# A change to a kernel

A Trainium2 kernel in raw Bass. Each change is traced through the code before it is run; then its result is given, and at the end why.

## The inputs

From the reference program:

~~~python
D_MODEL = 1024
BATCH = 1
SEQ = 512
DEPTH = 2
SSM_GROUP = 16
N_GROUPS = D_MODEL // SSM_GROUP
SSM_STATE = 64
N_HEADS = 16
HEAD_DIM = D_MODEL // N_HEADS
ATTN_DIM = N_HEADS * HEAD_DIM
D_FF = 4 * D_MODEL
Q_BLOCK = 128
N_A_LAYERS = DEPTH // 2
N_B_LAYERS = DEPTH - N_A_LAYERS
RMS_EPS = 1e-6
DT_MIN = 1e-3
DT_MAX = 1e-1
DEPTH_2 = 1
MEM_LEN = 256
DIFF_HEADS = 8
DIFF_HEAD_DIM = 64
DIFF_V_DIM = 2 * DIFF_HEAD_DIM
DIFF_QK_WIDTH = DIFF_HEADS * 2 * DIFF_HEAD_DIM
DIFF_WIDTH = DIFF_HEADS * DIFF_V_DIM
CONV_WIDTH = D_MODEL
CONV_K = 3
MEM_HEADS = 4
MEM_HEAD_DIM = 256
MEM_WIDTH = MEM_HEADS * MEM_HEAD_DIM
N_BRANCH = 3
D_FF_2 = 4 * D_MODEL
NORM_EPS = 1e-6
MASK_VALUE = -1e30
SPLIT_SIZES = (DIFF_QK_WIDTH, DIFF_QK_WIDTH, DIFF_WIDTH, 3 * CONV_WIDTH, MEM_WIDTH, N_BRANCH * D_MODEL)
SPLIT_POINTS = tuple(int(v) for v in np.cumsum(SPLIT_SIZES)[:-1])
PROJ_WIDTH = int(sum(SPLIT_SIZES))
_drawn_inputs = setup_inputs
def setup_inputs(seed=0):
    out = dict(first_inputs(seed))
    for name, value in second_inputs(seed + 1).items():
        if name != "x":
            out[name + "_2"] = value
    return out
def setup_inputs(seed=0):
    import zlib
    import numpy as np
    out = dict(_drawn_inputs(seed))
    spreads = {}
    factors = {'ssm_a_re': 64.0,
     'norm_mem_g_2': 8.0,
     'q_norm_g_2': 6.577,
     'k_norm_g_2': 6.163,
     'lam_k1_2': 2.997,
     'lam_q2_2': 24.141,
     'lam_k2_2': 64.0,
     'subln_g_2': 11.855,
     'mq_norm_g_2': 8.0,
     'mk_norm_g_2': 8.0,
     'norm_mlp_g_2': 3.802}
    for name, (base, spread) in spreads.items():
        noise = np.random.default_rng([zlib.crc32(name.encode()), seed]).standard_normal(out[name].shape)
        drawn = base * np.exp(spread * noise) if base else spread * noise
        out[name] = __import__('jax').numpy.asarray(drawn.astype(out[name].dtype))
    for name, factor in factors.items():
        out[name] = (out[name] * factor).astype(out[name].dtype)
    return out
~~~

## The kernel

This version passes the check below. Parts that the changes do not touch are left out, as marked.

~~~python
import math
from contextlib import ExitStack
import numpy as np
import concourse.bass as bass
from concourse import mybir
F32 = mybir.dt.float32
F32R = mybir.dt.float32r
ACT = mybir.ActivationFunctionType
ALU = mybir.AluOpType
AX = mybir.AxisListType
P = 128
D = 1024
L = 512
KC = D // P
TB = L // P
DFF = 4 * D
QUARTERS = DFF // D
EPS = 1e-6
# ... lines 19 to 31 left out
DH = 8
MH = 4
ML = 256
MB = ML // P
STAGES = [("glu", 16)]
# ... lines 37 to 44 left out
FIRST, COUNT, NSLAB = {}, dict(STAGES), 0
for _n, _c in STAGES:
    FIRST[_n] = NSLAB
    NSLAB += _c
RAW = 4
MEM_SLABS, MEM_PAIRS, MEM_ROWS = 16, 8, 4
# ... lines 51 to 55 left out
class Slab:
    def __init__(self, at, idx, it, body):
        self.at, self.idx, self.it, self.body = at, idx, it, body
    def done(self, d=0):
        n = self.at + d + 1
        return n if self.it is None else self.it * self.body + n
    def raw_full(self, d=0):
        n = 16 * ((self.at + d) // RAW + 1)
        return n if self.it is None else self.it * (16 * self.body // RAW) + n
    def chunk(self, per=1):
        n = self.idx // per
        return n if self.it is None else self.it * (self.body // per) + n
class Counts:
    def __init__(self):
        self.n, self.it, self.per = {}, None, {}
    def up(self, sem, by=1):
        self.n[sem] = self.n.get(sem, 0) + by
        return self.now(sem)
    def now(self, sem, d=0):
        n = self.n.get(sem, 0) + d
        return n if self.it is None or not self.per.get(sem) else self.it * self.per[sem] + n
def loop(eng, cnt, times, per):
    before = {s: cnt.n.get(s, 0) for s in per}
    with eng.Fori(0, times) as it:
        cnt.it, cnt.per = it, per
        yield it
        cnt.it, cnt.per = None, {}
# ... lines 83 to 85 left out
def slabs(eng, cnt, name, per, body=4, peel=0):
    first, count = FIRST[name], COUNT[name]
    if first + count == NSLAB:
        peel = count // body
    for s in range(min(peel * body, count)):
        yield Slab(first + s, s, None, 0)
    turns = count // body - peel
    if count % body or turns < 2:
        for s in range(peel * body, count):
            yield Slab(first + s, s, None, 0)
        return
    for it in loop(eng, cnt, turns, per):
        for s in range(body):
            yield Slab(first + peel * body + s, peel * body + s, it, body)
def two_blocks(nc, a):
    ctx = ExitStack()
    base = 16512
    KB = 1024
    def at(name, off, shape, dt=F32):
# ... lines 105 to 111 left out
    XH, XL = at("x_hi", P1 * KB, [KC, L], F32R), at("x_lo", (P1 + 16) * KB, [KC, L], F32R)
    AH, AL = at("a_hi", P2 * KB, [KC, L], F32R), at("a_lo", (P2 + 16) * KB, [KC, L], F32R)
    QH, QL = at("q_hi", P3 * KB, [KC, L], F32R), at("q_lo", (P3 + 16) * KB, [KC, L], F32R)
    KH, KL = at("k_hi", P4 * KB, [KC, L], F32R), at("k_lo", (P4 + 16) * KB, [KC, L], F32R)
    VH2, VL2 = at("v2_hi", P2 * KB, [TB, D], F32R), at("v2_lo", (P2 + 16) * KB, [TB, D], F32R)
# ... lines 117 to 131 left out
    MX = at("mem_x", P2 * KB, [KC, ML])
    KR, VR = at("mem_k_raw", (P2 + 8) * KB, [KC, ML]), at("mem_v_raw", (P2 + 16) * KB, [MB, D])
# ... lines 134 to 145 left out
    S = ss("ssm_s", G * NK * 4, [G, NK])
# ... lines 147 to 177 left out
    RB = sm("rms", [L])
    T, T2, SQ, ACC, PSQ = (sm(n, [L]) for n in ("t", "t2", "sq", "acc", "psq"))
    VAL = at("val", (P2 + 28) * KB, [L])
    ident = sm("ident", [P])
    onesd = sm("ones", [P])
# ... lines 183 to 206 left out
    with ctx:
        LIN = [pb("lin0"), pb("lin1")]
# ... lines 209 to 212 left out
        TRP = ctx.enter_context(nc.psum_tensor("tr", [P, 2 * 512], F32))
        TR = [TRP[:, 0:512], TRP[:, 512:1024], pb("tr2")]
        AUX = TR[2]
# ... lines 216 to 230 left out
        s_used, s_evac = sem("slab_used"), sem("slab_evac")
        s_x, s_hid = sem("x_ready"), sem("hid_ready")
        s_t, s_h = sem("t_ready"), sem("h_ready")
        s_step, s_astep, s_pstep = sem("dve_step"), sem("act_step"), sem("pool_step")
        s_in = [sem(f"in{i}") for i in range(7)]
        s_out = sem("out_written")
        s_ss, s_ms, s_v, s_rt = sem("sumsq_ready"), sem("meansq_ready"), sem("var_ready"), sem("root_ready")
        s_sig, s_sq, s_tp = sem("sig_ready"), sem("square_ready"), sem("transposed")
# ... lines 239 to 243 left out
        s_ph, s_pl, s_o, s_oh = sem("probs_hi"), sem("probs_lo"), sem("attn_out"), sem("attn_hi")
# ... lines 245 to 251 left out
        s_mg = sem("merged_ready")
        s_memin = sem("mem_in")
        s_cols, s_me, s_mex = sem("cols_in"), sem("mem_early_in"), sem("mem_scaled")
        s_mw = [sem(f"mem_w{i}") for i in range(RAW)]
        s_mu, s_mread, s_mst, s_kvr = sem("mem_slab_used"), sem("mem_pair_read"), sem("mem_stored"), sem("mem_kv_raw_in")
# ... lines 257 to 271 left out
        def _(sp):
# ... lines 273 to 308 left out
            def z_load(h):
                sp.wait_ge(s_zd[h], 16 * CH)
                sp.dma_start(ZB[:, h * KC // ZP:(h + 1) * KC // ZP, :],
                             a["z"][h * D // ZP:(h + 1) * D // ZP].rearrange("(n p) t -> p n t", p=P)).then_inc(s_zb[h], 16)
# ... lines 313 to 320 left out
            def loads(first, last):
                with sp.Fori(first // RAW, last // RAW) as it:
                    for s in range(RAW):
                        sp.wait_ge(s_lo, it * RAW + (s + 1 - RAW))
                        load(s, it * RAW + s, s_raw[s])
            def forget_rows(pair, par):
# ... lines 327 to 332 left out
                for r, (dst, src) in enumerate(((FQB, FPH), (FQB, FPL), (FKB, FNH), (FKB, FNL))):
                    sp.dma_start(dst[f + r:f + r + 1, par, :].bitcast(F32), src[h:h + 1, :].bitcast(F32)).then_inc(s_frow[par], 16)
# ... lines 335 to 352 left out
        def _(pe):
            c = Counts()
            def linear(sl, xh, xl, cols=L, mid=None, ready=None, mid_at=3):
                b = (sl.at) % 2
                pe.wait_ge(s_lo, sl.done())
                if sl.at >= 2:
                    pe.wait_ge(s_evac, sl.done(-2))
                out = LIN[b][:, 0:cols]
                for k in range(KC):
                    if ready is not None:
                        pe.wait_ge(s_x, ready(k))
                    if k == mid_at and mid is not None:
                        mid()
                    w = slice(k * P, (k + 1) * P)
                    nc.tensor.matmul(out, WH[:, b, w], xh[:, k, 0:cols], start=(k == 0), stop=False)
                    nc.tensor.matmul(out, WH[:, b, w], xl[:, k, 0:cols], start=False, stop=False)
                    last = nc.tensor.matmul(out, WL[:, b, w], xh[:, k, 0:cols], start=False, stop=(k == KC - 1))
                last.then_inc(s_used, 1)
            def mean_square(cols=L, wait=True):
                pe.wait_ge(s_ss, c.up(s_ss))
                nc.tensor.matmul(AUX[:, 0:cols], onesd[:], ACC[:, 0:cols], start=True, stop=True).then_inc(s_ms, 1)
# ... lines 374 to 454 left out
            def within(b):
                pe.wait_ge(s_mt[b % 2], 16 * CH * (b // 2 + 1))
                if WB[b] in MB_OF:
                    pe.wait_ge(s_mread, max(p for p in range(MEM_PAIRS) if MB_OF[p] is WB[b]) + 1)
# ... lines 459 to 501 left out
            stage("glu", QH, QL, ready=chunks(), mid=glu_wait, mid_at=4)
            def mlp(name):
                ready = chunks()
                hid0 = c.now(s_hid)
                buf = [(AH, AL), (QH, QL)]
                for part in ("up0", "up1", "down0", "up2", "down1", "up3", "down2", "down3"):
                    q = int(part[-1])
                    if part[:-1] == "up":
                        stage(f"{name}.{part}", XH, XL, L, ready, True)
                        ready = None
# ... lines 512 to 516 left out
            def to_keys(name, xh, xl, cols=L, blocks=TB, first=None, behind=None):
# ... lines 518 to 523 left out
                for sl in slabs(pe, c, name, {s_x: 4}, peel=1):
                    def mid():
# ... lines 526 to 532 left out
                def last_turn():
                    pe.wait_ge(s_evac, FIRST[name] + COUNT[name])
# ... lines 535 to 559 left out
            def causal_values(out, vh, vl, ph, pl, cols):
                for kb in range(TB):
# ... lines 562 to 564 left out
                    dst = out[:, kb * P:L]
# ... lines 566 to 568 left out
                last.then_inc(s_o, 1)
# ... lines 570 to 580 left out
            def probs_out(pair, par):
# ... lines 582 to 595 left out
                product(TB - 1, False).then_inc(s_o, 1)
            X0 = c.now(s_x)
            early = [Slab(FIRST["fox_o"] + i, i, None, 0) for i in range(2)]
            def fox_o_part(sl, chunks_of):
# ... lines 600 to 609 left out
                if chunks_of[-1] == KC - 1:
                    last.then_inc(s_used, 1)
# ... lines 612 to 617 left out
            for pair in range(HEADS // 2):
                more = pair + 1 < HEADS // 2
                nxt = qkv[3 * pair + 3:3 * pair + 6]
                if more:
                    linear(nxt[0], XH, XL)
# ... lines 623 to 629 left out
                if more:
                    linear(nxt[1], AH, AL, mid=lambda: probs_out(pair, 0), mid_at=5)
# ... lines 632 to 637 left out
                if more:
                    linear(nxt[2], AH, AL)
# ... lines 640 to 645 left out
            c.up(s_x, HEADS)
            for sl in early:
                fox_o_part(sl, range(KC - 1, KC))
            for i in range(2, COUNT["fox_o"]):
                linear(Slab(FIRST["fox_o"] + i, i, None, 0), QH, QL)
            mlp("mlp2")
            def final_mean_squares():
                pe.wait_ge(s_xcomb, 1)
                nc.tensor.matmul(AUX[:], onesd[:], SQ[:], start=True, stop=True).then_inc(s_ms, 1)
                nc.tensor.matmul(TR[1][:], onesd[:], ACC[:], start=True, stop=True).then_inc(s_ms, 1)
            def head_norm(name, ones, xh, xl, cols=L, group=1, ready=None, first=None, before_last=None):
                def means(i):
                    pe.wait_ge(s_sq, c.up(s_sq))
                    nc.tensor.matmul(AUX[:, 0:cols], ones[:], SQ[:, 0:cols],
                                     start=i % group == 0, stop=i % group == group - 1).then_inc(s_ms, 1)
                for i in range(COUNT[name]):
                    late = i == 1 and ready is not None
                    mid = first if i == 0 else final_mean_squares if late else (lambda: means(i - 1))
                    if before_last is not None and i == COUNT[name] - 1:
                        before_last()
                    linear(Slab(FIRST[name] + i, i, None, 0), xh, xl, cols, mid, None if i else ready)
                    if late:
                        means(0)
                return lambda: means(COUNT[name] - 1)
            def dif_scores(h, comp):
                rows = slice(HD * comp, HD * comp + HD)
                for bank in BANKS:
                    for i, qb in enumerate(bank):
                        n, q = (qb + 1) * P, slice(qb * P, (qb + 1) * P)
                        nc.tensor.matmul(CS[qb], QH[rows, h, q], KH[rows, h, 0:n], start=(i == 0), stop=False)
                        nc.tensor.matmul(CS[qb], QH[rows, h, q], KL[rows, h, 0:n], start=False, stop=False)
                        nc.tensor.matmul(CS[qb], QL[rows, h, q], KH[rows, h, 0:n], start=False, stop=False)
                for bank in BANKS:
                    for qb in bank:
                        last = nc.tensor.matmul(CS[qb][:, qb * P:(qb + 1) * P], identr[:], maskr[:], start=False, stop=(qb == bank[-1]))
                    last.then_inc(s_sc, 1)
            dif_x0 = c.now(s_x)
            def first_scores():
                pe.wait_ge(s_x, dif_x0 + 2 * KC + 1)
                dif_scores(0, 0)
            def second_scores():
                pe.wait_ge(s_e, c.up(s_e, TB))
                dif_scores(0, 1)
            tail = head_norm("dif_q", bo64, XH, XL, ready=chunks())
# ... lines 690 to 695 stand in the diff
                if h == 0:
                    pe.wait_ge(s_x, c.now(s_x))
                causal_transposes(D_E[0])
                pe.wait_ge(s_e, c.up(s_e, TB))
                if h + 1 < DH:
                    dif_scores(h + 1, 0)
                linear(Slab(FIRST["conv"] + 3 * h + 2, 3 * h + 2, None, 0), XH, XL)
                pe.wait_ge(s_pl, c.up(s_pl, 3))
                causal_values(TR[0], VH2, VL2, D_PH, D_PL, slice(h * P, (h + 1) * P))
# ... lines 705 to 720 stand in the diff
            for mb in range(MB):
                last = nc.tensor.matmul(TR[1][:, mb * HD:(mb + 1) * HD], ACC[:, mb * P:(mb + 1) * P], onesd[:, 0:HD],
                                        start=(mb == 0), stop=(mb == MB - 1))
            last.then_inc(s_keym, 1)
            def key_means():
                pe.wait_ge(s_ksq, c.up(s_ksq))
                for j in range(2):
                    last = nc.tensor.matmul(AUX[:, 0:ML], onesd[:], KSQ[:, j * ML:(j + 1) * ML], start=(j == 0), stop=(j == 1))
                last.then_inc(s_km, 1)
            def conv_out():
                for sl in slabs(pe, c, "conv_o", {s_ksq: 1}):
                    if sl.idx % 2 == 0:
                        linear(sl, XH, XL, mid=key_means if sl.idx % 4 == 2 else None)
                    else:
                        if sl.idx == 1:
                            pe.wait_ge(s_x, c.now(s_x))
                        linear(sl, KH, KL)
# ... lines 738 to 748 left out
            def mem_gate(i, mid=None):
                linear(Slab(FIRST["mem_g"] + i, i, None, 0), XH, XL, mid=mid)
            mem_x0 = c.now(s_x)
            def first_mem_scores():
                pe.wait_ge(s_x, mem_x0 + 2)
                pe.wait_ge(s_mkv, 4 * MH)
                mem_scores(0)
            tail = head_norm("mem_q", onesd, XH, XL, L, 2, before_last=first_mem_scores)
            for h in range(MH):
# ... lines 758 to 771 left out
                if h >= 1:
                    pe.wait_ge(s_x, c.now(s_x, 2 * h))
                for j in range(2):
# ... lines 775 to 779 left out
                    last.then_inc(s_o, 1)
# ... lines 781 to 784 left out
        def _(act):
            c = Counts()
            def split_hi(sl):
# ... lines 788 to 790 left out
                if sl.at >= 0:
                    act.wait_ge(s_used, sl.done())
# ... lines 793 to 795 left out
            def hi(dst, src, scale=1.0):
                nc.scalar.activation(dst, src, ACT.Copy, scale=scale).then_inc(s_h, 1)
            def root(y, ms, per=D, ready=s_ms):
                act.wait_ge(ready, c.up(ready))
                i = PERS.index(per) if per else len(PERS)
                nc.scalar.activation(y, ms, ACT.Abs_reciprocal_sqrt, bias=epsc[:, i:i + 1]).then_inc(s_rt, 1)
                c.up(s_rt)
            def root_and_half_square(y, ms, t, per):
                root(y, ms, per)
                act.wait_ge(s_rt, c.now(s_rt))
                nc.scalar.activation(t, y, ACT.Square, scale=0.5 ** 0.5).then_inc(s_rt, 1)
                c.up(s_rt)
            act.dma_start(T2[:, 0:5 * G], a["ssm_s"]).then_inc(s_in[0], 16)
            act.dma_start(COLT[:], a["cols"]).then_inc(s_cols, 16)
            for dst, name in ((Bre, "b_re"), (Bim, "b_im")):
                act.dma_start(dst[:], a[name]).then_inc(s_in[5], 16)
            act.dma_start(VECT[:], a["vecs"]).then_inc(s_in[2], 16)
            for dst, name in ((Cre, "c_re"), (Cim, "c_im")):
                act.dma_start(dst[:], a[name]).then_inc(s_in[4], 16)
# ... lines 815 to 844 left out
            act.wait_ge(s_rt, c.now(s_rt))
            nc.scalar.activation(SA["rms"], SA["rms_a"], ACT.Copy).then_inc(s_rt, 1)
# ... lines 847 to 853 left out
            def inflow_weights(b):
# ... lines 855 to 857 left out
                for j in range(2):
                    nc.scalar.activation(WI[b % 2][:, 4 * j:4 * j + 4, :].rearrange("p g n -> p (g n)"), TR[j][:], ACT.Copy).then_inc(s_wi, 1)
# ... lines 860 to 911 left out
            for sl in slabs(act, c, "glu", {s_t: 2}, peel=1):
                split_hi(sl)
                if sl.idx % 2:
                    n = sl.chunk(2)
                    act.wait_ge(s_used, sl.done())
                    nc.scalar.activation(SQ[:].rearrange("p (b i j) -> p j i b", i=SI, j=CH),
                                         LIN[sl.at % 2][:].rearrange("p (j i b) -> p j i b", j=CH, i=SI), ACT.Sigmoid).then_inc(s_sig, 1)
# ... lines 919 to 941 left out
            def keys(name, dst, blocks=TB, behind=None):
                for sl in slabs(act, c, name, {s_tp: 4}, peel=int(behind is not None)):
                    split_hi(sl)
                    if behind is not None and sl.idx == 0:
                        behind()
                    act.wait_ge(s_tp, c.up(s_tp))
                    hi(dst[:, 0:blocks, bass.ds(sl.chunk() * P, P)], TR[0][:, 0:blocks * P].rearrange("p (b d) -> p b d", b=blocks))
# ... lines 949 to 954 left out
            def fox_q_hi(j):
                act.wait_ge(s_evac, fox_slab(j).done())
                for par in range(2):
                    hi(FQB[HALF[par], par, :], T[HALF[par], :])
                    nc.scalar.activation(FQA[HALF[par], par, :], T[HALF[par], :], ACT.Copy).then_inc(s_dup, 1)
            def fox_k_hi(j):
                act.wait_ge(s_evac, fox_slab(j).done())
                for par in range(2):
                    hi(FKA[HALF[par], par, :], T[HALF[par], :])
                    nc.scalar.activation(FKA[HALF[1 - par], par, :], T[HALF[par], :], ACT.Copy).then_inc(s_dup, 1)
            act.wait_ge(s_v, c.up(s_v))
            nc.scalar.activation(FT[hd, :], FS[hd, :], ACT.Exp, scale=-1.0).then_inc(s_rt, 1)
            c.up(s_rt)
            act.wait_ge(s_v, c.up(s_v))
            nc.scalar.activation(FT[hd, :], FT[hd, :], ACT.Ln).then_inc(s_rt, 1)
# ... lines 970 to 978 left out
            def causal_hi(dst):
                act.wait_ge(s_tp, c.up(s_tp))
                for bank, n in ((0, L), (1, L), (2, 2 * P)):
                    nc.scalar.activation(dst[:, bank * L:bank * L + n], TR[bank][:, 0:n], ACT.Copy).then_inc(s_ph, 1)
            FOLD = (SQ, PSQ)
            def fox_fold(par):
                act.wait_ge(s_o, c.up(s_o))
                nc.scalar.activation(FOLD[par][0:HD, :], TR[0][HD:P, :], ACT.Copy).then_inc(s_fold, 1)
            def fox_out(par, ch):
                act.wait_ge(s_sum, 2 * ch + par + 1)
                nc.scalar.activation(QH[HALF[par], ch, :], ACC[HALF[par], :], ACT.Copy).then_inc(s_oh, 1)
# ... lines 990 to 1019 left out
            def residual_hi(name, g):
                for sl in slabs(act, c, name, {}):
                    split_hi(sl)
                    act.wait_ge(s_evac, sl.done())
                    hi(row(XH, sl.chunk()), row(R, sl.chunk()), gain(g, sl.chunk()))
            act.wait_ge(s_v, c.up(s_v))
            nc.scalar.activation(lam2[:], lam2[:], ACT.Exp).then_inc(s_rt, 1)
            c.up(s_rt)
            residual_hi("fox_o", "mlp1")
            act.wait_ge(s_gfm, 1)
            mlp("mlp2", (("final_mix", XH),), True)
            split_hi(Slab(FIRST["dif_q"], 0, None, 0))
            root(RB[:], AUX[:], None)
            root(PSQ[:], TR[1][:])
            def head_norm(name, dst, bufs, cols=L, group=1, per=D, before_last=None):
                def his(first):
                    for i in range(first, first + group):
                        act.wait_ge(s_t, c.up(s_t))
                        hi(dst[:, i, :], bufs[i % len(bufs)][:, 0:cols])
                for i in range(COUNT[name]):
                    sl = Slab(FIRST[name] + i, i, None, 0)
                    if before_last is not None and i == COUNT[name] - 1:
                        before_last()
                    act.wait_ge(s_evac, sl.done())
                    nc.scalar.activation(SQ[:, 0:cols], bufs[i % len(bufs)][:, 0:cols], ACT.Square).then_inc(s_sq, 1)
                    if i and i % group == 0:
                        his(i - group)
                    if sl.at != FIRST["dif_q"]:
                        split_hi(sl)
                    if i % group == group - 1:
                        root_and_half_square(ACC[:, 0:cols], AUX[:, 0:cols], T2[:, 0:cols], per)
                    else:
                        act.wait_ge(s_ms, c.up(s_ms))
                his(COUNT[name] - group)
            head_norm("dif_q", QH, (T, VAL))
            head_norm("dif_k", KH, (T, VAL), before_last=lambda: causal_exps(D_E[0], 0))
            keys("dif_v", VH2, behind=lambda: causal_exps(D_E[1], 1))
            def dif_out(n):
                act.wait_ge(s_t, c.up(s_t))
                hi(QH[:, n, :], T[:])
            for h in range(DH):
                conv = [Slab(FIRST["conv"] + 3 * h + i, 3 * h + i, None, 0) for i in range(3)]
                if h:
                    causal_exps(D_E[1], 1)
                if h:
                    dif_out(h - 1)
                split_hi(conv[0])
                split_hi(conv[1])
                causal_hi(D_PH)
                if h + 1 < DH:
                    causal_exps(D_E[0], 0)
                split_hi(conv[2])
                act.wait_ge(s_t, c.up(s_t))
                hi(KH[:, h, :], CY[:, h, :])
                act.wait_ge(s_o, c.up(s_o))
                nc.scalar.activation(T[:], TR[0][:], ACT.Copy).then_inc(s_oh, 1)
# ... lines 1076 to 1095 stand in the diff
            nc.scalar.activation(KEYR[:], KEYM, ACT.Abs_reciprocal_sqrt, bias=epsc[:, 0:1]).then_inc(s_keyr, 1)
            def heads(t, n):
                return t[:, bass.ds(n * 2, 2), :].rearrange("p j m -> p (j m)") if not isinstance(n, int) else t[:, 2 * n:2 * n + 2, :].rearrange("p j m -> p (j m)")
            def conv_out():
                act.wait_ge(s_krt, 1)
                for sl in slabs(act, c, "conv_o", {s_mg: 2, s_kt: 1, s_km: 1, s_kn: 1}):
                    split_hi(sl)
                    h = sl.chunk(4)
                    if sl.idx % 2 == 0:
                        act.wait_ge(s_evac, sl.done())
                        nc.scalar.activation(SQ[:], T[:], ACT.Sigmoid, bias=gain("bg1", sl.chunk(2))).then_inc(s_sig, 1)
                    else:
                        c.up(s_mg)
                    if sl.idx % 4 == 0:
                        act.wait_ge(s_kt, c.up(s_kt))
                        nc.scalar.activation(KSQ[:], heads(KR, h), ACT.Square).then_inc(s_ksq, 1)
                    if sl.idx % 4 == 1:
                        for mb in range(MB):
                            v = bass.ds(h * 2 * P, 2 * P) if not isinstance(h, int) else slice(2 * h * P, 2 * (h + 1) * P)
                            nc.scalar.activation(MVH[:, mb, v], VR[:, mb, v], ACT.Copy, scale=KEYR[:, mb:mb + 1]).then_inc(s_vhi, 1)
                    if sl.idx % 4 == 2:
                        act.wait_ge(s_km, c.up(s_km))
                        nc.scalar.activation(KACC[:], AUX[:, 0:ML], ACT.Abs_reciprocal_sqrt, bias=epsc[:, 1:2]).then_inc(s_kroot, 1)
                    if sl.idx % 4 == 3:
                        act.wait_ge(s_kn, c.up(s_kn))
                        nc.scalar.activation(heads(MKH, h), heads(KR, h), ACT.Copy).then_inc(s_khi, 1)
# ... lines 1122 to 1128 left out
            head_norm("mem_q", KH, MBUF, L, 2, 2 * P, mem_exps)
            for h in range(MH):
                split_hi(Slab(FIRST["mem_g"] + 2 * h, 2 * h, None, 0))
                act.wait_ge(s_tp, c.up(s_tp))
                for kb in range(MB):
                    nc.scalar.activation(M_PH[:, kb, :], TR[kb][:], ACT.Copy).then_inc(s_ph, 1)
# ... lines 1135 to 1137 left out
                for j in range(2):
                    act.wait_ge(s_o, c.up(s_o))
                    nc.scalar.activation(KH[:, 2 * h + j, :], MO[j][:], ACT.Copy).then_inc(s_oh, 1)
            act.wait_ge(s_evac, FIRST["mem_g"] + COUNT["mem_g"])
            for n in range(KC):
                nc.scalar.activation(MG[n][:], MG[n][:], ACT.Sigmoid, bias=gain("bg2", n)).then_inc(s_sig, 1)
            for n in range(KC):
                split_hi(Slab(FIRST["mem_o"] + n, n, None, 0))
                act.wait_ge(s_mg, c.up(s_mg))
# ... lines 1147 to 1150 left out
        def _(dve):
# ... lines 1152 to 1158 left out
            def split_lo(sl):
                if sl.at + 2 >= NSLAB: return
                b, r = (sl.at + 2) % 2, (sl.at + 2) % RAW
                dve.wait_ge(s_hi, sl.done(2))
                TT(WL[:, b, :], raw[:, r, :], f32(WH[:, b, :]), ALU.subtract).then_inc(s_lo, 1)
            def lo(dst, src, h, ready, scale=1.0):
                dve.wait_ge(s_h, c.up(s_h))
                STT(out=dst, in0=src, scalar=scale, in1=f32(h), op0=ALU.mult, op1=ALU.subtract).then_inc(ready, 1)
# ... lines 1167 to 1172 left out
            def split_read():
                dve.wait_ge(s_x, c.now(s_x))
            def inv_root(y, ms, t, eps=EPS):
                dve.wait_ge(s_rt, c.up(s_rt))
                refine(y, ms, t, eps)
            def refine(y, ms, t, eps):
                after(STT(out=t, in0=y, scalar=-0.5, in1=y, op0=ALU.mult, op1=ALU.mult))
                after(STT(out=t, in0=ms, scalar=eps, in1=t, op0=ALU.add, op1=ALU.mult))
                after(STT(out=y, in0=t, scalar=1.5, in1=y, op0=ALU.add, op1=ALU.mult))
            def minus_inv_rms(y, ms, cols, per):
                t = T2[:, 0:cols]
                dve.wait_ge(s_rt, c.up(s_rt, 2))
                after(STT(out=t, in0=ms, scalar=EPS * per / D, in1=t, op0=ALU.add, op1=ALU.mult))
                after(STT(out=y, in0=t, scalar=-1.5, in1=y, op0=ALU.add, op1=ALU.mult))
# ... lines 1187 to 1246 left out
            nc.vector.tensor_reduce(SA["var"], AUX[:].rearrange("p (g k) -> p k g", k=NK), axis=AX.X, op=ALU.add).then_inc(s_v, 1)
            dve.wait_ge(s_rt, c.up(s_rt, 2))
# ... lines 1249 to 1312 left out
            for sl in slabs(dve, c, "glu", {s_sig: 2, s_t: 2, s_h: 2, s_x: 2}, peel=1):
                if sl.idx % 2 == 0:
                    dve.wait_ge(s_used, sl.done())
                    nc.vector.tensor_copy(VAL[:].rearrange("p (b i j) -> p j i b", i=SI, j=CH),
                                          LIN[sl.at % 2][:].rearrange("p (j i b) -> p j i b", j=CH, i=SI)).then_inc(s_evac, 1)
                    split_lo(sl)
                else:
# ... lines 1320 to 1322 left out
                    TT(T[:], VAL[:], SQ[:], ALU.mult).then_inc(s_evac, 1)
                    dve.wait_ge(s_evac, sl.done())
                    TT(row(R, n), row(R, n), T[:], ALU.add).then_inc(s_t, 1)
# ... lines 1326 to 1328 left out
            def mlp(name, next_gain):
                hid = ((AH, AL), (QH, QL))
                for part in ("up0", "up1", "down0", "up2", "down1", "up3", "down2", "down3"):
# ... lines 1332 to 1334 left out
                    for sl in slabs(dve, c, f"{name}.{part}", {s_t: 4, s_h: 4, s_hid: 4} if up else {s_h: 4 * len(next_gain), s_x: 4 * len(next_gain)} if last else {}, peel=int(part == "up0")):
                        dve.wait_ge(s_used, sl.done())
                        n = sl.chunk()
                        if up:
# ... lines 1339 to 1342 left out
                            TT(T[:], LIN[sl.at % 2][:], RB[:], ALU.mult).then_inc(s_evac, 1)
                            dve.wait_ge(s_evac, sl.done())
                            STT(out=T2[:], in0=T[:], scalar=0.0, in1=T[:], op0=ALU.max, op1=ALU.mult).then_inc(s_t, 1)
# ... lines 1346 to 1350 left out
                        else:
                            dve.wait_ge(s_evac, sl.done(-1))
                            TT(row(R, n), row(R, n), LIN[sl.at % 2][:], ALU.add).then_inc(s_evac, 1)
# ... lines 1354 to 1358 left out
                dve.wait_ge(s_evac, FIRST[name + ".down3"] + KC)
            mlp("mlp1", (("mix1", XH, XL), ("kv", AH, AL)))
            def keys(name, rb, h, l, cols=L, blocks=TB, behind=None):
                for sl in slabs(dve, c, name, {s_h: 4, s_x: 4}, peel=int(behind is not None)):
                    dve.wait_ge(s_used, sl.done())
                    TT((T, T2)[sl.idx % 2][:, 0:cols], LIN[sl.at % 2][:, 0:cols], rb, ALU.mult).then_inc(s_evac, 1)
                    split_lo(sl)
                    if behind is not None and sl.idx == 0:
                        behind()
                    s = bass.ds(sl.chunk() * P, P)
                    lo(l[:, 0:blocks, s], TR[0][:, 0:cols].rearrange("p (b d) -> p b d", b=blocks), h[:, 0:blocks, s], s_x)
            split_lo(Slab(FIRST["fox_f"], 0, None, 0))
            inv_rms(RB[:], AUX[:])
            def fox_evac(j, scale):
                sl = Slab(FIRST["fox_qkv"] + j, j, None, 0)
                dve.wait_ge(s_used, sl.done())
                dve.wait_ge(s_qk, c.now(s_qk))
                dve.wait_ge(s_dup, c.now(s_dup))
                STT(out=T[:], in0=LIN[sl.at % 2][:], scalar=scale, in1=RB[:], op0=ALU.mult, op1=ALU.mult).then_inc(s_evac, 1)
# ... lines 1378 to 1387 left out
            def fox_value(j):
                sl = Slab(FIRST["fox_qkv"] + j, j, None, 0)
                dve.wait_ge(s_used, sl.done())
                dve.wait_ge(s_vt, c.now(s_vt))
                TT(T2[:], LIN[sl.at % 2][:], RB[:], ALU.mult).then_inc(s_evac, 1)
# ... lines 1393 to 1395 left out
            dve.wait_ge(s_used, f_slab.done())
            TT(FZ[hd, :], LIN[f_slab.at % 2][hd, :], RB[hd, :], ALU.mult).then_inc(s_evac, 1)
# ... lines 1398 to 1401 left out
            dve.wait_ge(s_rt, c.up(s_rt))
            TS(FT[hd, :], FT[hd, :], 1.0, None, ALU.add).then_inc(s_v, 1)
            dve.wait_ge(s_rt, c.up(s_rt))
# ... lines 1405 to 1418 left out
            def causal_max(comp=0):
                for bank in BANKS:
                    dve.wait_ge(s_sc, c.up(s_sc))
                    for qb in bank:
                        i = nc.vector.tensor_reduce(mx[:, comp, qb:qb + 1], CS[qb], axis=AX.X, op=ALU.max, negate=True)
                    i.then_inc(s_mx, 1)
            def causal_lo(h, l):
                for bank, n in ((0, L), (1, L), (2, 2 * P)):
                    dve.wait_ge(s_ph, c.up(s_ph))
                    s = slice(bank * L, bank * L + n)
                    TT(l[:, s], TR[bank][:, 0:n], f32(h[:, s]), ALU.subtract).then_inc(s_pl, 1)
# ... lines 1430 to 1436 left out
            def fox_sum(par):
                dve.wait_ge(s_fold, c.up(s_fold))
                dve.wait_ge(s_x, c.now(s_x))
                TT(ACC[HALF[par], :], TR[0][0:HD, :], FOLD[par][0:HD, :], ALU.add).then_inc(s_sum, 1)
            def fox_out(par, ch):
                dve.wait_ge(s_oh, c.up(s_oh))
                TT(QL[HALF[par], ch, :], ACC[HALF[par], :], f32(QH[HALF[par], ch, :]), ALU.subtract).then_inc(s_x, 1)
# ... lines 1444 to 1449 left out
            for pair in range(HEADS // 2):
# ... lines 1451 to 1471 left out
                if more:
                    causal_max()
# ... lines 1474 to 1476 left out
            def residual(name, g):
                for sl in slabs(dve, c, name, {s_h: 4, s_x: 4}):
                    n = sl.chunk()
                    dve.wait_ge(s_used, sl.done())
                    TT(row(R, n), row(R, n), LIN[sl.at % 2][:], ALU.add).then_inc(s_evac, 1)
                    split_lo(sl)
                    dve.wait_ge(s_evac, sl.done())
                    lo(row(XL, n), row(R, n), row(XH, n), s_x, gain(g, n))
            dve.wait_ge(s_in[3], 16)
            for i in range(2):
                after(TT(T[:, 0:HD], lamv[:, 2 * i * HD:(2 * i + 1) * HD], lamv[:, (2 * i + 1) * HD:(2 * i + 2) * HD], ALU.mult))
                r = nc.vector.tensor_reduce(lam2[:, i:i + 1], T[:, 0:HD], axis=AX.X, op=ALU.add)
# ... lines 1489 to 1492 left out
            TS(col["qg"], col["qg"], -HD ** -0.5, None, ALU.mult)
            TS(col["kg"], col["kg"], -1.0, None, ALU.mult)
            TS(col["sub"], col["sub"], -(1.0 - LAM_INIT) * (2 * HD / D) ** 0.5, None, ALU.mult)
            for n in ("mq0", "mq1", "mk0", "mk1"):
                scale = -(2 * P / D) ** 0.5 * ((2 * P) ** -0.5 if n[1] == "q" else 1.0)
                i = TS(col[n], col[n], scale, None, ALU.mult)
            after(i)
            dve.wait_ge(s_rt, c.up(s_rt))
            after(TT(nlam[:], lam2[:, 1:2], lam2[:, 0:1], ALU.subtract))
            after(TS(nlam[:], nlam[:], -LAM_INIT, None, ALU.add))
# ... lines 1503 to 1516 stand in the diff
                for i in range(COUNT[name]):
# ... lines 1518 to 1526 stand in the diff
                        split_lo(sl)
                    if i % group < group - 1:
                        continue
                    if in_last is not None and i == COUNT[name] - 1:
                        in_last()
                    minus_inv_rms(ACC[:, 0:cols], AUX[:, 0:cols], cols, per)
                    dve.wait_ge(s_evac, sl.done())
                    for j in range(group):
                        s = bufs[(i - group + 1 + j) % len(bufs)][:, 0:cols]
# ... lines 1536 to 1546 stand in the diff
                after(TS(rs[:, 1, :], rs[:, 1, :], nlam[:], None, ALU.mult))
                for qb in (q for bank in BANKS for q in bank):
                    s = slice(E_OFF[qb], E_OFF[qb] + (qb + 1) * P)
                    after(TS(D_E[0][:, s], D_E[0][:, s], rs[:, 0, qb:qb + 1], None, ALU.mult))
                    STT(out=D_E[0][:, s], in0=D_E[1][:, s], scalar=rs[:, 1, qb:qb + 1], in1=D_E[0][:, s],
                        op0=ALU.mult, op1=ALU.add).then_inc(s_p, 1)
            def dif_norm():
                minus_inv_rms(ACC[:], AUX[:], L, 2 * HD)
                dve.wait_ge(s_oh, c.up(s_oh))
                STT(out=T[:], in0=T[:], scalar=col["sub"], in1=ACC[:], op0=ALU.mult, op1=ALU.mult).then_inc(s_t, 1)
                c.up(s_t)
            def dif_lo(n):
                lo(QL[:, n, :], T[:], QH[:, n, :], s_x)
            for h in range(DH):
                conv = [Slab(FIRST["conv"] + 3 * h + i, 3 * h + i, None, 0) for i in range(3)]
                if h:
                    causal_max(1)
# ... lines 1564 to 1566 left out
                dve.wait_ge(s_used, conv[0].done())
                TT(u, LIN[conv[0].at % 2][:], RB[:], ALU.mult).then_inc(s_evac, 1)
                split_lo(conv[0])
                if h:
                    dif_lo(h - 1)
                dve.wait_ge(s_used, conv[1].done())
                dve.wait_ge(s_evac, conv[0].done())
                TT(u, LIN[conv[1].at % 2][:], u, ALU.mult).then_inc(s_evac, 1)
                split_lo(conv[1])
                dve.wait_ge(s_evac, conv[1].done())
                after(TT(u, u, RB[:], ALU.mult))
                causal_lo(D_PH, D_PL)
                if h + 1 < DH:
                    causal_max(0)
# ... lines 1581 to 1583 left out
                dve.wait_ge(s_used, conv[2].done())
                TT(y, LIN[conv[2].at % 2][:], y, ALU.mult).then_inc(s_evac, 1)
                split_lo(conv[2])
                dve.wait_ge(s_evac, conv[2].done())
                TT(y, y, RB[:], ALU.mult).then_inc(s_t, 1)
# ... lines 1589 to 1592 left out
            def mixed(name, first=False):
                per = {s_sig: 2, s_mg: 2}
                for sl in slabs(dve, c, name, per):
                    dve.wait_ge(s_used, sl.done())
                    if sl.idx % 2 == 0:
                        split_read()
                        TT(T[:], LIN[sl.at % 2][:], RB[:], ALU.mult).then_inc(s_evac, 1)
# ... lines 1600 to 1603 left out
                    if first:
                        TT(row(M, n), LIN[sl.at % 2][:], SQ[:], ALU.mult).then_inc(s_evac, 1)
                        split_lo(sl)
                        dve.sem_inc(s_mg, 1)
                        c.up(s_mg)
                        continue
                    TT(T2[:], LIN[sl.at % 2][:], SQ[:], ALU.mult).then_inc(s_evac, 1)
                    split_lo(sl)
                    dve.wait_ge(s_evac, sl.done())
                    TT(row(M, n), row(M, n), T2[:], ALU.add).then_inc(s_mg, 1)
# ... lines 1614 to 1619 left out
            dve.wait_ge(s_kvr, 16 * 2 * MH)
            def heads(t, n):
                return t[:, bass.ds(n * 2, 2), :] if not isinstance(n, int) else t[:, 2 * n:2 * n + 2, :]
            def conv_out():
                for sl in slabs(dve, c, "conv_o", {s_sig: 2, s_mg: 2, s_kroot: 1, s_khi: 1, s_vhi: 2, s_step: 3}):
                    dve.wait_ge(s_used, sl.done())
                    h, n = sl.chunk(4), sl.chunk(2)
                    if sl.idx % 2 == 0:
                        split_read()
                        TT(T[:], LIN[sl.at % 2][:], RB[:], ALU.mult).then_inc(s_evac, 1)
                    else:
                        dve.wait_ge(s_sig, c.up(s_sig))
                        TT(T2[:], LIN[sl.at % 2][:], SQ[:], ALU.mult).then_inc(s_evac, 1)
                    split_lo(sl)
                    if sl.idx % 2:
                        dve.wait_ge(s_evac, sl.done())
                        TT(row(M, n), row(M, n), T2[:], ALU.add).then_inc(s_mg, 1)
                        c.up(s_mg)
                    if sl.idx % 4 == 0:
                        TT(heads(KR, h), heads(KR, h), MRB[:].unsqueeze(1).to_broadcast([P, 2, ML]), ALU.mult).then_inc(s_kt, 1)
# ... lines 1640 to 1654 left out
                    if sl.idx % 4 == 3:
                        dve.wait_ge(s_khi, c.up(s_khi))
                        TT(heads(MKL, h), heads(KR, h), f32(heads(MKH, h)), ALU.subtract).then_inc(s_mkv, 2)
# ... lines 1658 to 1665 left out
            def mem_gate(i):
                sl = Slab(FIRST["mem_g"] + i, i, None, 0)
                dve.wait_ge(s_used, sl.done())
                TT(MG[i][:], LIN[sl.at % 2][:], RB[:], ALU.mult).then_inc(s_evac, 1)
# ... lines 1670 to 1691 left out
            for n in range(KC):
                sl = Slab(FIRST["mem_o"] + n, n, None, 0)
                dve.wait_ge(s_used, sl.done())
                dve.wait_ge(s_sig, c.up(s_sig))
                if n:
                    dve.wait_ge(s_mg, c.now(s_mg))
                TT(T2[:], LIN[sl.at % 2][:], MG[n][:], ALU.mult).then_inc(s_evac, 1)
                split_lo(sl)
                dve.wait_ge(s_evac, sl.done())
                TT(M[:, n, :], M[:, n, :], T2[:], ALU.add).then_inc(s_mg, 1)
# ... lines 1702 to 1708 left out
        def _(pool):
# ... lines 1710 to 1769 left out
            def residual_squares(stage):
                for n in range(KC):
                    pool.wait_ge(s_evac, FIRST[stage] + n + 1)
# ... lines 1773 to 1787 left out
            pool.wait_ge(s_memin, 16)
# ... lines 1789 to 1793 left out
def kernel(**inputs):
# ... lines 1795 to 1803 left out
        up, down = cols(w1), [cols(w2[q * D:(q + 1) * D]) for q in range(QUARTERS)]
# ... lines 1805 to 1848 left out
    arrays = dict(
# ... lines 1850 to 1854 left out
        mem=x["mem_2"][0].T.reshape(KC, P, ML).transpose(1, 0, 2))
    arrays = {n: np.ascontiguousarray(v) for n, v in arrays.items()}
    aps = {n: nc.dram_tensor(n, v.shape, F32, kind="ExternalInput").ap() for n, v in arrays.items()}
    aps["z"] = nc.dram_tensor("z_scratch", (D, L), F32, kind="Internal").ap()
    aps["kv"] = nc.dram_tensor("kv_scratch", (MEM_PAIRS, P, 2 * ML), F32, kind="Internal").ap()
    aps["out"] = nc.dram_tensor("out", (P, KC, L), F32, kind="ExternalOutput").ap()
# ... lines 1861 to 1863 left out
~~~

## The check

Each version is built for the chip and then run in the instruction-level simulator with its race detector on. The run must end, and the outputs must be finite and agree with the reference within bounds. A version can fail by a data race, a semaphore race, a deadlock, NaN or inf, wrong values, a read of memory that it has not written, or a refusal by the build. The simulator fills memory that was never written with NaN and refuses most reads of bytes that still belong to an earlier tile. The race detector takes semaphore waits and drains, with what follows from them, as order. Queue order serves between TensorE's matmuls and transposes, except in the row-tile case below; on another engine it does not order a compute instruction's write after an earlier compute instruction's read, whatever the distance. It also counts as data races, when nothing orders them, two engines on one PSUM bank and 32-partition quadrant, reads included; two matmuls from different row tiles of one tiling mode into one bank and quadrant; and two Pool instructions in which different Q7 cores both read or both write the same 16 partitions, the cores being counted from each operand's start partition. A wait on an engine's compute instruction covers its earlier compute instructions. Most reads of SBUF or PSUM bytes last written under another tensor's name are refused, padding included.

## Change 1, to the kernel above

~~~diff
--- before.py
+++ after.py
@@ -690,6 +690,9 @@
             tail = head_norm("dif_k", bo64, XH, XL, first=tail, before_last=first_scores)
             c.up(s_x, 2 * KC)
             tail = to_keys("dif_v", XH, XL, first=tail, behind=second_scores)
+            def head_mean_square():
+                pe.wait_ge(s_sq, c.up(s_sq))
+                nc.tensor.matmul(AUX[:], onesd[:], SQ[:], start=True, stop=True).then_inc(s_ms, 1)
             for h in range(DH):
                 for i in range(2):
                     linear(Slab(FIRST["conv"] + 3 * h + i, 3 * h + i, None, 0), XH, XL, mid=tail if h + i == 0 else None)
@@ -705,16 +708,19 @@
                 if h + 1 < DH:
                     pe.wait_ge(s_e, c.up(s_e, TB))
                     dif_scores(h + 1, 1)
-                pe.wait_ge(s_sq, c.up(s_sq))
-                nc.tensor.matmul(AUX[:], onesd[:], SQ[:], start=True, stop=True).then_inc(s_ms, 1)
+                if h + 1 < DH:
+                    head_mean_square()
             c.up(s_x, 2 * DH)
+            def last_head():
+                pe.wait_ge(s_x, c.now(s_x))
             def mixed(name, xh, xl):
                 for sl in slabs(pe, c, name, {}, peel=1):
                     if sl.idx % 2 == 0:
-                        linear(sl, XH, XL)
+                        linear(sl, XH, XL, mid=head_mean_square if sl.idx == 0 else None, mid_at=4)
+                    elif sl.idx == 1:
+                        pe.wait_ge(s_x, c.now(s_x, -1))
+                        linear(sl, xh, xl, mid=last_head, mid_at=KC - 1)
                     else:
-                        if sl.idx == 1:
-                            pe.wait_ge(s_x, c.now(s_x))
                         linear(sl, xh, xl)
             mixed("dif_o", QH, QL)
             mean_square(ML)
@@ -1076,20 +1082,27 @@
                 nc.scalar.activation(SQ[:], TR[0][:], ACT.Square).then_inc(s_sq, 1)
                 root_and_half_square(ACC[:], AUX[:], T2[:], 2 * HD)
             dif_out(DH - 1)
+            def memory_in(i):
+                if i == 0:
+                    act.wait_ge(s_evac, FIRST["conv"] + COUNT["conv"])
+                    act.wait_ge(s_o, c.now(s_o))
+                    act.dma_start(MX[:], a["mem"]).then_inc(s_memin, 16)
+                    for h in range(MH):
+                        act.dma_start(KR[:, 2 * h:2 * h + 2, :].rearrange("p j m -> p (j m)"), a["kv"][h]).then_inc(s_kvr, 16)
+                if i == 2:
+                    for h in range(MH):
+                        act.dma_start(VR[:, :, 2 * h * P:2 * (h + 1) * P],
+                                      a["kv"][MH + h].rearrange("p (b d) -> p b d", b=MB)).then_inc(s_kvr, 16)
             def mixed(name, b):
-                for sl in slabs(act, c, name, {s_mg: 2}):
+                for sl in slabs(act, c, name, {s_mg: 2}, peel=1):
                     split_hi(sl)
                     if sl.idx % 2 == 0:
                         act.wait_ge(s_evac, sl.done())
                         nc.scalar.activation(SQ[:], T[:], ACT.Sigmoid, bias=gain(b, sl.chunk(2))).then_inc(s_sig, 1)
+                        if sl.it is None:
+                            memory_in(sl.idx)
                     else:
                         c.up(s_mg)
-            act.wait_ge(s_evac, FIRST["conv"] + COUNT["conv"])
-            act.wait_ge(s_o, c.now(s_o))
-            act.dma_start(MX[:], a["mem"]).then_inc(s_memin, 16)
-            for h in range(MH):
-                act.dma_start(KR[:, 2 * h:2 * h + 2, :].rearrange("p j m -> p (j m)"), a["kv"][h]).then_inc(s_kvr, 16)
-                act.dma_start(VR[:, :, 2 * h * P:2 * (h + 1) * P], a["kv"][MH + h].rearrange("p (b d) -> p b d", b=MB)).then_inc(s_kvr, 16)
             mixed("dif_o", "bg0")
             root(MRB[:], AUX[:, 0:ML])
             act.wait_ge(s_keym, 1)
@@ -1503,14 +1516,14 @@
             residual("fox_o", "mlp1")
             dve.wait_ge(s_gfm, 1)
             mlp("mlp2", (("final_mix", XH, XL),))
-            split_lo(Slab(FIRST["dif_q"], 0, None, 0))
             dve.wait_ge(s_xsum, 1)
             STT(out=SQ[:], in0=ACC[:], scalar=EPS, in1=PSQ[:], op0=ALU.mult, op1=ALU.add).then_inc(s_xcomb, 1)
+            split_lo(Slab(FIRST["dif_q"], 0, None, 0))
             inv_root(RB[:], AUX[:], T2[:], EPS * EPS)
             resid_root = c.up(s_rt)
             def norm_resid(n):
                 STT(out=R[:, n, :], in0=R[:, n, :], scalar=gain("final", n), in1=PSQ[:], op0=ALU.mult, op1=ALU.mult).then_inc(s_rnorm, 1)
-            def head_norm(name, rb, gs, h, l, bufs, cols=L, group=1, per=D, before_last=None, in_last=None):
+            def head_norm(name, rb, gs, h, l, bufs, cols=L, group=1, per=D, before_last=None, in_last=None, pair_first=False):
                 def los(first):
                     for i in range(first, first + group):
                         lo(l[:, i, :], bufs[i % len(bufs)][:, 0:cols], h[:, i, :], s_x)
@@ -1518,9 +1531,10 @@
                     sl = Slab(FIRST[name] + i, i, None, 0)
                     if before_last is not None and i == COUNT[name] - 1:
                         before_last()
-                    dve.wait_ge(s_used, sl.done())
-                    split_read()
-                    TT(bufs[i % len(bufs)][:, 0:cols], LIN[sl.at % 2][:, 0:cols], rb, ALU.mult).then_inc(s_evac, 1)
+                    for n in range(2 * i if pair_first and i < 2 else i, 2 if pair_first and i == 0 else i + 1):
+                        dve.wait_ge(s_used, FIRST[name] + n + 1)
+                        split_read()
+                        TT(bufs[n % len(bufs)][:, 0:cols], LIN[(FIRST[name] + n) % 2][:, 0:cols], rb, ALU.mult).then_inc(s_evac, 1)
                     if i and i % group == 0:
                         los(i - group)
                     if sl.at != FIRST["dif_q"]:
@@ -1536,11 +1550,13 @@
                         STT(out=s, in0=s, scalar=col[gs[j]], in1=ACC[:, 0:cols], op0=ALU.mult, op1=ALU.mult).then_inc(s_t, 1)
                         c.up(s_t)
                 los(COUNT[name] - group)
-            head_norm("dif_q", RB[:], ["qg"], QH, QL, (T, VAL))
+            head_norm("dif_q", RB[:], ["qg"], QH, QL, (T, VAL), pair_first=True)
             head_norm("dif_k", RB[:], ["kg"], KH, KL, (T, VAL), before_last=causal_max)
-            dve.wait_ge(s_rt, resid_root)
-            refine(PSQ[:], TR[1][:], T2[:], EPS)
-            keys("dif_v", RB[:], VH2, VL2, behind=lambda: causal_max(1))
+            def behind_first_values():
+                causal_max(1)
+                dve.wait_ge(s_rt, resid_root)
+                refine(PSQ[:], TR[1][:], ACC[:], EPS)
+            keys("dif_v", RB[:], VH2, VL2, behind=behind_first_values)
             def dif_probs():
                 dve.wait_ge(s_e, c.up(s_e, 2 * TB))
                 after(nc.vector.reciprocal(rs[:], sums[:]))
~~~

### Trace

1. Hunks in order, no judgement.
 - PE: `head_mean_square` (waits `s_sq`, writes AUX from SQ, increments `s_ms`) is now called for heads 0 to 6 in the loop. For head 7 it runs inside `dif_o` slab 0 at k=4.
 - PE: the `s_x` wait of slab 1 is split into count−1 at its start and the full count at k=7.
 - ACT: the loads of MX, KR and VR move into `mixed` at slabs 0 and 2 (`s_memin`, `s_kvr`), with `peel=1`.
 - DVE: the `s_xcomb` STT (writes SQ) now precedes `split_lo` of `dif_q` slab 0.
 - DVE: `head_norm` with `pair_first` evacuates slabs 0 and 1 (LIN[0/1] to T and VAL) in trip 0.
 - DVE: `refine(PSQ, TR[1])` moves behind the first `dif_v` slab, with ACC as scratch in place of T2.

2. Does the head 7 mean square deadlock? ACT's root waits `s_ms`, which PE now gives at k=4 of `dif_o` slab 0. That slab needs `s_lo` for itself. DVE's `split_lo(sl)` makes slab at+2, so `split_lo(conv[1])` of head 7 (conv slab 22) makes index 24, taken as `dif_o` 0. It precedes `dif_norm` on DVE, and ACT's `split_hi(conv[1])` precedes the Square. PE reaches k=4, so the chain goes on. `sl.idx == 0` occurs only in the peeled turn, so `c.up(s_sq)` is counted once.

3. Are QH and QL chunks ready for slab 1? The 16 `s_x` increments are two per head. `c.now(s_x, -1)` leaves one outstanding, and `last_head` takes it before the k=7 matmuls. The last increment should be `dif_lo(7)`, but the lines after `TT(y, y, RB[:]...)` are left out, so its place is not visible. The full wait needs `dif_norm(7)`, which needs the `s_ms` that slab 0 has already given: no cycle.

4. Are the moved loads still behind the old readers? MX and KR lie over v2_hi (P2 to P2+16), VR over v2_lo. The two waits, `s_evac` to the end of conv and `c.now(s_o)`, moved with the block and stand before the first DMA. VR at slab 2 follows on the same ACT queue, behind those waits. The total on `s_kvr` stays 8 × 16 = 128, which is what `dve.wait_ge(s_kvr, 16 * 2 * MH)` asks. Pool's `s_memin` is needed only by `mean_square(ML)`, after `mixed`. Loads only become later; the waits of their printed readers stay.

5. Does the earlier xcomb STT lose an order? It waits `s_xsum` for ACC and PSQ. The `split_lo` that used to precede it brought `s_hi`, hence `s_used` of `dif_q` 0. PE waits `s_xcomb` in slab 1, and slab 0 does not depend on it, so the new sequence cannot block. The last earlier use of SQ is in left-out lines.

6. `pair_first` trips on DVE. i=0: `range(0, 2)`, so slab 0 goes to T and slab 1 to VAL. i=1: `range(2, 2)`, nothing. i=2: `range(2, 3)`, slab 2 to T. i=7: slab 7 to VAL. Every slab is evacuated once, in order, so `s_evac` values still match. T is rewritten at i=2 after `los(0)` of i=1, with `split_read` covering it. VAL is written after `s_used` of slab 1, as before. PE's slab 1 needs `s_xcomb` only, already given, so DVE's wait for it in trip 0 ends.

7. What did the old place of evacuation 1 order? Formerly DVE did, in order: evacuate 0, `minus_inv_rms` 0 (reads AUX), STT on T, then evacuate 1. ACT's Square of VAL waits `s_evac` of slab 1, so `s_sq` number 1 came after DVE's AUX read. Now evacuation 1 precedes `minus_inv_rms` 0. Does anything else hold PE back from rewriting AUX?

8. The chain by hand, counting within `dif_q`:
 - PE: slab 1, then `means(0)`: AUX written, `s_ms`.
 - ACT trip 0: `root_and_half_square(ACC, AUX, T2)`, two `s_rt` increments.
 - DVE trip 0: `dve.wait_ge(s_rt, c.up(s_rt, 2))`, then `STT(out=t, in0=ms, ...)` with `ms` = AUX[:, 0:512].
 - ACT trip 1: `act.wait_ge(s_evac, sl.done())` for slab 1 is already met. Square of VAL into SQ, `s_sq`. Its wait for `s_t` is in `his(0)`, after that Square.
 - PE trip 2: `linear` of slab 2 has `mid` = `means(1)` at k=3. It waits `s_lo` of slab 2 (DVE's `split_lo(dif_q 0)`, before `head_norm`) and `s_evac` of slab 0 (before `minus_inv_rms` 0). Then `means(1)` waits only `s_sq`, and its matmul with start=True writes AUX[:, 0:512].
 
9. DVE's read of AUX and PE's write of AUX are thus both released by ACT's half square, on separate branches. No wait on PE's side comes from a DVE instruction at or after that read. `ready` is None for slab 2, so `s_x` gives nothing either. AUX is TR[2], one bank, the same 128 partitions. The Trainium skill's page on PSUM says a TensorE write and a VectorE access to one bank and quadrant at once is a collision, not arbitrated. The timing is also close: DVE's 512-column STT and ACT's 512-column Square start on the same event, and PE may already be parked at k=3.

10. Could the hazard recur at later trips? At i=2 evacuation 2 comes after `minus_inv_rms` 1, so `s_sq` number 2 again follows the AUX read. Only `means(1)` is exposed. ACC is safe: ACT's next root follows `his(0)`, which waits `s_t`, and DVE's STT had by then read ACC.

11. `refine(PSQ, TR[1], ACC)`: in `keys`, it runs after the first `dif_v` evacuation and `causal_max(1)`. The `head_norm` uses of ACC are finished through `los`. `resid_root` was already met. Whether CS uses TR[1] is left out; nothing is concluded there.

12. Weighing: the head 7 move and the load move hold by the printed waits. The AUX conflict follows from fully printed lines on every schedule as a missing order, and it comes early in `dif_q`, before the other altered places apart from the xcomb STT. The forecast is a data race: PE's `means(1)` write against DVE's `minus_inv_rms` read of AUX in trip 0.

Verdict before the run: it fails with a data race (chance of passing: 5 in 100).

### Result

The version failed with a data race.

~~~text
PsumBankConflict: PSUM bank conflict (core 0): PE WRITE(tr2) and the earlier DVE READ(tr2) both use PSUM bank 7, partitions 0-31, and nothing orders them: the earlier instruction is DVE instruction #1072 and engine PE is only synchronized with DVE instructions through #1071.
Prior Instruction I-15911 : DVE TensorScalarPtr wait:S[root_ready]>=12 out=[dt.float32@t2_130_set:[[512, 128], [1, 512]]] in=[dt.float32@tr2_set:[[512, 128], [1, 512]], 0.000001, dt.float32@t2_130_set:[[512, 128], [1, 512]]] op0=AluOpType.add reverse0=False op1=AluOpType.mult reverse1=False apply_transpose=False is_tensor_scalar_addr=False is_scalar_tensor_tensor=True is_tensor_tensor_scan=False negate_second_output=False  update:S[dve_step]++1
Current Instruction I-5316 :  PE Matmult wait:S[square_ready]>=2 out=[dt.float32@tr2_set:[[512, 128], [1, 512]]] in=[dt.float32@sq_131_set:[[512, 128], [1, 512]], dt.float32@ones64_137_set:[[128, 128], [1, 128]]] start_tensor_calc=True stop_tensor_calc=True tile_size=(128, 128) tile_position=(0, 0)  update:S[meansq_ready]++1
~~~

## Why change 1 failed

Another version passed the same check. Against the failing version:

~~~diff
--- before.py
+++ after.py
@@ -656,7 +656,8 @@
             def head_norm(name, ones, xh, xl, cols=L, group=1, ready=None, first=None, before_last=None):
                 def means(i):
                     pe.wait_ge(s_sq, c.up(s_sq))
-                    nc.tensor.matmul(AUX[:, 0:cols], ones[:], SQ[:, 0:cols],
+                    out = AUX if i != 1 or ready is None else TR[0]
+                    nc.tensor.matmul(out[:, 0:cols], ones[:], SQ[:, 0:cols],
                                      start=i % group == 0, stop=i % group == group - 1).then_inc(s_ms, 1)
                 for i in range(COUNT[name]):
                     late = i == 1 and ready is not None
@@ -1037,7 +1038,7 @@
             split_hi(Slab(FIRST["dif_q"], 0, None, 0))
             root(RB[:], AUX[:], None)
             root(PSQ[:], TR[1][:])
-            def head_norm(name, dst, bufs, cols=L, group=1, per=D, before_last=None):
+            def head_norm(name, dst, bufs, cols=L, group=1, per=D, before_last=None, pair_first=False):
                 def his(first):
                     for i in range(first, first + group):
                         act.wait_ge(s_t, c.up(s_t))
@@ -1053,11 +1054,12 @@
                     if sl.at != FIRST["dif_q"]:
                         split_hi(sl)
                     if i % group == group - 1:
-                        root_and_half_square(ACC[:, 0:cols], AUX[:, 0:cols], T2[:, 0:cols], per)
+                        ms = TR[0] if pair_first and i == 1 else AUX
+                        root_and_half_square(ACC[:, 0:cols], ms[:, 0:cols], T2[:, 0:cols], per)
                     else:
                         act.wait_ge(s_ms, c.up(s_ms))
                 his(COUNT[name] - group)
-            head_norm("dif_q", QH, (T, VAL))
+            head_norm("dif_q", QH, (T, VAL), pair_first=True)
             head_norm("dif_k", KH, (T, VAL), before_last=lambda: causal_exps(D_E[0], 0))
             keys("dif_v", VH2, behind=lambda: causal_exps(D_E[1], 1))
             def dif_out(n):
@@ -1543,7 +1545,7 @@
                         continue
                     if in_last is not None and i == COUNT[name] - 1:
                         in_last()
-                    minus_inv_rms(ACC[:, 0:cols], AUX[:, 0:cols], cols, per)
+                    minus_inv_rms(ACC[:, 0:cols], (TR[0] if pair_first and i == 1 else AUX)[:, 0:cols], cols, per)
                     dve.wait_ge(s_evac, sl.done())
                     for j in range(group):
                         s = bufs[(i - group + 1 + j) % len(bufs)][:, 0:cols]
~~~

The message pairs DVE's first step of `minus_inv_rms` in trip 0 of `dif_q` (`root_ready>=12`, reads tr2) with PE's `means(1)` (`square_ready>=2`, writes tr2, which is AUX).

With `pair_first=True`, the loop `range(0, 2)` evacuates slabs 0 and 1 before that read. ACT's trip-1 Square waits only for slab 1's `s_evac`, so it may run once the half square is done, the event that also frees DVE's read. PE's slab 2 runs `means(1)` at k=3, whose own wait is `s_sq` alone; the slab's waits on `s_lo` and on slab 0's `s_evac` name DVE work before the read. PE is thus ordered after DVE #1071, likely evacuation 1, but not after #1072.

Before the change the same two lines were safe: evacuation 1 followed `minus_inv_rms` on DVE, so the second `s_sq` increment carried the read.

The repair gives trip 1 another bank on all three engines: `TR[0]` in `means`, in ACT's `ms`, and in DVE's `minus_inv_rms`. This removes the conflict rather than hiding it. `means(2)` returns to AUX, but its `s_sq` needs evacuation 2, which follows both reads.

Deciding rule: a TensorE write and a VectorE read of one bank and quadrant need an order (message and the Trainium skill's PSUM page). The skill says the hardware does not arbitrate: an overlap raises `PSUM_COLLISION` and can spoil data, so a run on the chip could return wrong data (not run there).

The trace in hindsight. The forecast was right. Steps 7 to 9 decided it, and the message names step 9's pair; `square_ready>=2` is the second increment, which step 7, counting from zero, calls `s_sq` number 1.

Step 6 is false where it says PE's slab 1 "needs `s_xcomb` only": `linear` also waits `pe.wait_ge(s_lo, sl.done())` and the `s_evac` of two slabs back. Step 8's "already met" is likely but not ordered by the code: evacuation 1 waits `s_used` of slab 1 and can still be running beside `means(0)` and ACT's root; ACT's Square then waits for it. Neither point touches the verdict.

Left-out lines carry step 2's index 24 as `dif_o` 0 (stage table), step 3's place for `dif_lo(7)`, step 4's Pool claim on `s_memin` and step 6's last trip. The passing run meets these doubts only as far as the simulator checks.

To carry over. When an evacuation moves ahead of a read of a shared PSUM bank, check whether its semaphore was what carried that read to the next TensorE write of the bank.
